# Blocked (two-level) scan of the S5 chunk states on the vector engine

A Trainium2 kernel in raw Bass, reviewed for correctness before it was run.

## The reference

~~~python
import math
import jax, jax.numpy as jnp
from jax import lax
import numpy as np
D_MODEL = 1024
BATCH = 1
SEQ = 512
DEPTH = 2
DEC_BATCH = 8
DEC_SEQ = 8
PAST_LEN = 2048
PAGE_SIZE = 128
N_MIXERS = 2
N_MLA_LAYERS = (DEPTH + N_MIXERS - 1) // N_MIXERS
N_SSM_LAYERS = DEPTH // N_MIXERS
N_HEADS = 16
D_NOPE = 64
D_ROPE = 32
D_V = 64
Q_LORA = 512
KV_LORA = 256
ROPE_THETA = 10000.0
Q_BLOCK = 128
D_IN_MLA = Q_LORA + KV_LORA + D_ROPE
GROUP_SIZE = 16
N_GROUPS = D_MODEL // GROUP_SIZE
STATE_DIM = 64
DT_MIN = 1e-3
DT_MAX = 1e-1
D_FF = 4 * D_MODEL
EPS = 1e-6
kernel_name = "hybrid_mla_s5_decoder_step"
def _rmsnorm(x, g):
    xf = x.astype(jnp.float32)
    y = xf * lax.rsqrt(jnp.mean(xf * xf, axis=-1, keepdims=True) + EPS)
    return (y * g.astype(jnp.float32)).astype(x.dtype)
def _rope_tables(pos):
    half = D_ROPE // 2
    inv = ROPE_THETA ** (-jnp.arange(half, dtype=jnp.float32) / half)
    ang = pos.astype(jnp.float32)[:, None] * inv[None, :]
    return jnp.cos(ang), jnp.sin(ang)
def _apply_rope(x, cos, sin):
    half = D_ROPE // 2
    xf = x.astype(jnp.float32)
    x1, x2 = xf[..., :half], xf[..., half:]
    return jnp.concatenate([x1 * cos - x2 * sin, x2 * cos + x1 * sin], axis=-1).astype(x.dtype)
def _mla_project(h, pos, w_in, g_q, g_kv, w_q_up):
    B, L, _ = h.shape
    proj = h @ w_in
    c_q = _rmsnorm(proj[..., :Q_LORA], g_q)
    c_kv = _rmsnorm(proj[..., Q_LORA:Q_LORA + KV_LORA], g_kv)
    k_pe = proj[..., Q_LORA + KV_LORA:]
    q = (c_q @ w_q_up).reshape(B, L, N_HEADS, D_NOPE + D_ROPE)
    cos, sin = _rope_tables(pos)
    q_nope = q[..., :D_NOPE]
    q_pe = _apply_rope(q[..., D_NOPE:], cos[:, None, :], sin[:, None, :])
    k_pe = _apply_rope(k_pe, cos, sin)
    return q_nope, q_pe, c_kv, k_pe
def _mla_prompt(h, w_in, g_q, g_kv, w_q_up, w_kv_up, w_o):
    B, L, _ = h.shape
    pos = jnp.arange(L, dtype=jnp.int32)
    q_nope, q_pe, c_kv, k_pe = _mla_project(h, pos, w_in, g_q, g_kv, w_q_up)
    kv = (c_kv @ w_kv_up).reshape(B, L, N_HEADS, D_NOPE + D_V)
    k_nope, v = kv[..., :D_NOPE], kv[..., D_NOPE:]
    scale = (D_NOPE + D_ROPE) ** -0.5
    outs = []
    for blk in range(L // Q_BLOCK):
        q0, q1 = blk * Q_BLOCK, (blk + 1) * Q_BLOCK
        s = (jnp.einsum('bqhn,bkhn->bhqk', q_nope[:, q0:q1], k_nope[:, :q1])
             + jnp.einsum('bqhd,bkd->bhqk', q_pe[:, q0:q1], k_pe[:, :q1])).astype(jnp.float32) * scale
        mask = pos[q0:q1, None] >= pos[None, :q1]
        p = jax.nn.softmax(jnp.where(mask, s, -jnp.inf), axis=-1).astype(v.dtype)
        outs.append(jnp.einsum('bhqk,bkhv->bqhv', p, v[:, :q1]))
    o = jnp.concatenate(outs, axis=1).reshape(B, L, N_HEADS * D_V)
    return o @ w_o, c_kv, k_pe
def _mla_sample(h, ckv_pool, kpe_pool, page_table, w_in, g_q, g_kv, w_q_up, w_kv_up, w_o):
    B, L, _ = h.shape
    past = page_table.shape[1] * PAGE_SIZE
    pos = past + jnp.arange(L, dtype=jnp.int32)
    q_nope, q_pe, c_kv, k_pe = _mla_project(h, pos, w_in, g_q, g_kv, w_q_up)
    w_kv = w_kv_up.reshape(KV_LORA, N_HEADS, D_NOPE + D_V)
    w_uk, w_uv = w_kv[..., :D_NOPE], w_kv[..., D_NOPE:]
    q_lat = jnp.einsum('bqhn,rhn->bqhr', q_nope, w_uk)
    ckv_past = ckv_pool[page_table].reshape(B, past, KV_LORA)
    kpe_past = kpe_pool[page_table].reshape(B, past, D_ROPE)
    scale = (D_NOPE + D_ROPE) ** -0.5
    s_past = (jnp.einsum('bqhr,bkr->bhqk', q_lat, ckv_past)
              + jnp.einsum('bqhd,bkd->bhqk', q_pe, kpe_past)).astype(jnp.float32) * scale
    s_new = (jnp.einsum('bqhr,bkr->bhqk', q_lat, c_kv)
             + jnp.einsum('bqhd,bkd->bhqk', q_pe, k_pe)).astype(jnp.float32) * scale
    causal = jnp.tril(jnp.ones((L, L), dtype=bool))
    s = jnp.concatenate([s_past, jnp.where(causal, s_new, -jnp.inf)], axis=-1)
    p = jax.nn.softmax(s, axis=-1).astype(c_kv.dtype)
    o_lat = (jnp.einsum('bhqk,bkr->bqhr', p[..., :past], ckv_past)
             + jnp.einsum('bhqk,bkr->bqhr', p[..., past:], c_kv))
    o = jnp.einsum('bqhr,rhv->bqhv', o_lat, w_uv).reshape(B, L, N_HEADS * D_V)
    return o @ w_o, c_kv, k_pe
def _s5(h, h0_re, h0_im, a_re, a_im, log_dt, b_re, b_im, c_re, c_im, d, w_glu):
    B, L, D = h.shape
    a = lax.complex(a_re.astype(jnp.float32), a_im.astype(jnp.float32))
    dta = jnp.exp(log_dt.astype(jnp.float32))[:, None] * a
    a_bar = jnp.exp(dta)
    b = lax.complex(b_re.astype(jnp.float32), b_im.astype(jnp.float32))
    b_bar = ((a_bar - 1.0) / a)[..., None] * b
    u = h.astype(jnp.float32).reshape(B, L, N_GROUPS, GROUP_SIZE)
    bu = jnp.einsum('blgs,gps->blgp', u.astype(jnp.complex64), b_bar)
    a_seq = jnp.broadcast_to(a_bar, bu.shape)
    def combine(e1, e2):
        a1, x1 = e1
        a2, x2 = e2
        return a2 * a1, a2 * x1 + x2
    _, states = lax.associative_scan(combine, (a_seq, bu), axis=1)
    if h0_re is not None:
        h0 = lax.complex(h0_re.astype(jnp.float32), h0_im.astype(jnp.float32))
        t = jnp.arange(1, L + 1, dtype=jnp.float32)
        decay = jnp.exp(t[:, None, None] * dta)
        states = states + decay[None] * h0[:, None]
    c = lax.complex(c_re.astype(jnp.float32), c_im.astype(jnp.float32))
    y = jnp.real(jnp.einsum('gsp,blgp->blgs', c, states)).reshape(B, L, D)
    y = (y + d.astype(jnp.float32) * h.astype(jnp.float32)).astype(h.dtype)
    g = jax.nn.gelu(y)
    ab = g @ w_glu
    out = ab[..., :D] * jax.nn.sigmoid(ab[..., D:])
    final = states[:, -1]
    return out, jnp.real(final), jnp.imag(final)
def _mlp(h, w1, w2):
    z = jax.nn.relu(h @ w1)
    return (z * z) @ w2
def setup_inputs(seed: int = 0) -> dict:
    key = jax.random.key(seed)
    ks = jax.random.split(key, 32)
    f32 = jnp.float32
    n_pages = PAST_LEN // PAGE_SIZE
    n_used = DEC_BATCH * n_pages
    n_phys = n_used + n_used // 4
    nrm = lambda k, shape, s: jax.random.normal(k, shape, f32) * s
    perm = jax.random.permutation(ks[0], n_phys)
    page_table = perm[:n_used].reshape(DEC_BATCH, n_pages).astype(jnp.int32)
    n_idx = jnp.arange(STATE_DIM, dtype=f32)
    return {
        "x_prompt": nrm(ks[1], (BATCH, SEQ, D_MODEL), 1.0),
        "x_sample": nrm(ks[2], (DEC_BATCH, DEC_SEQ, D_MODEL), 1.0),
        "cache_ckv": nrm(ks[3], (N_MLA_LAYERS, n_phys, PAGE_SIZE, KV_LORA), 1.0),
        "cache_kpe": nrm(ks[4], (N_MLA_LAYERS, n_phys, PAGE_SIZE, D_ROPE), 1.0),
        "state_ssm_re": nrm(ks[5], (N_SSM_LAYERS, DEC_BATCH, N_GROUPS, STATE_DIM), 0.5),
        "state_ssm_im": nrm(ks[6], (N_SSM_LAYERS, DEC_BATCH, N_GROUPS, STATE_DIM), 0.5),
        "page_table": page_table,
        "norm_mix": 1.0 + nrm(ks[7], (DEPTH, D_MODEL), 0.02),
        "norm_mlp": 1.0 + nrm(ks[8], (DEPTH, D_MODEL), 0.02),
        "norm_final": 1.0 + nrm(ks[9], (D_MODEL,), 0.02),
        "mla_w_in": nrm(ks[10], (N_MLA_LAYERS, D_MODEL, D_IN_MLA), D_MODEL ** -0.5),
        "mla_q_norm": 1.0 + nrm(ks[11], (N_MLA_LAYERS, Q_LORA), 0.02),
        "mla_kv_norm": 1.0 + nrm(ks[12], (N_MLA_LAYERS, KV_LORA), 0.02),
        "mla_w_q_up": nrm(ks[13], (N_MLA_LAYERS, Q_LORA, N_HEADS * (D_NOPE + D_ROPE)), Q_LORA ** -0.5),
        "mla_w_kv_up": nrm(ks[14], (N_MLA_LAYERS, KV_LORA, N_HEADS * (D_NOPE + D_V)), KV_LORA ** -0.5),
        "mla_w_o": nrm(ks[15], (N_MLA_LAYERS, N_HEADS * D_V, D_MODEL), (N_HEADS * D_V) ** -0.5),
        "ssm_a_re": -0.5 + nrm(ks[16], (N_SSM_LAYERS, N_GROUPS, STATE_DIM), 0.01),
        "ssm_a_im": math.pi * n_idx + nrm(ks[17], (N_SSM_LAYERS, N_GROUPS, STATE_DIM), 0.01),
        "ssm_log_dt": jax.random.uniform(ks[18], (N_SSM_LAYERS, N_GROUPS), f32, math.log(DT_MIN), math.log(DT_MAX)),
        "ssm_b_re": nrm(ks[19], (N_SSM_LAYERS, N_GROUPS, STATE_DIM, GROUP_SIZE), (2 * GROUP_SIZE) ** -0.5),
        "ssm_b_im": nrm(ks[20], (N_SSM_LAYERS, N_GROUPS, STATE_DIM, GROUP_SIZE), (2 * GROUP_SIZE) ** -0.5),
        "ssm_c_re": nrm(ks[21], (N_SSM_LAYERS, N_GROUPS, GROUP_SIZE, STATE_DIM), (2 * STATE_DIM) ** -0.5),
        "ssm_c_im": nrm(ks[22], (N_SSM_LAYERS, N_GROUPS, GROUP_SIZE, STATE_DIM), (2 * STATE_DIM) ** -0.5),
        "ssm_d": nrm(ks[23], (N_SSM_LAYERS, D_MODEL), 1.0),
        "ssm_w_glu": nrm(ks[24], (N_SSM_LAYERS, D_MODEL, 2 * D_MODEL), D_MODEL ** -0.5),
        "mlp_w1": nrm(ks[25], (DEPTH, D_MODEL, D_FF), D_MODEL ** -0.5),
        "mlp_w2": nrm(ks[26], (DEPTH, D_FF, D_MODEL), D_FF ** -0.5),
    }
def reference(x_prompt, x_sample, cache_ckv, cache_kpe, state_ssm_re, state_ssm_im, page_table,
              norm_mix, norm_mlp, norm_final, mla_w_in, mla_q_norm, mla_kv_norm, mla_w_q_up,
              mla_w_kv_up, mla_w_o, ssm_a_re, ssm_a_im, ssm_log_dt, ssm_b_re, ssm_b_im, ssm_c_re,
              ssm_c_im, ssm_d, ssm_w_glu, mlp_w1, mlp_w2):
    xp, xs = x_prompt, x_sample
    p_ckv, p_kpe, p_re, p_im = [], [], [], []
    s_ckv, s_kpe, s_re, s_im = [], [], [], []
    for i in range(DEPTH):
        j = i // N_MIXERS
        hp = _rmsnorm(xp, norm_mix[i])
        hs = _rmsnorm(xs, norm_mix[i])
        if i % N_MIXERS == 0:
            w = (mla_w_in[j], mla_q_norm[j], mla_kv_norm[j], mla_w_q_up[j], mla_w_kv_up[j], mla_w_o[j])
            op, ckv_p, kpe_p = _mla_prompt(hp, *w)
            osm, ckv_s, kpe_s = _mla_sample(hs, cache_ckv[j], cache_kpe[j], page_table, *w)
            p_ckv.append(ckv_p); p_kpe.append(kpe_p)
            s_ckv.append(ckv_s); s_kpe.append(kpe_s)
        else:
            w = (ssm_a_re[j], ssm_a_im[j], ssm_log_dt[j], ssm_b_re[j], ssm_b_im[j],
                 ssm_c_re[j], ssm_c_im[j], ssm_d[j], ssm_w_glu[j])
            op, re_p, im_p = _s5(hp, None, None, *w)
            osm, re_s, im_s = _s5(hs, state_ssm_re[j], state_ssm_im[j], *w)
            p_re.append(re_p); p_im.append(im_p)
            s_re.append(re_s); s_im.append(im_s)
        xp = xp + op
        xs = xs + osm
        xp = xp + _mlp(_rmsnorm(xp, norm_mlp[i]), mlp_w1[i], mlp_w2[i])
        xs = xs + _mlp(_rmsnorm(xs, norm_mlp[i]), mlp_w1[i], mlp_w2[i])
    y_prompt = _rmsnorm(xp, norm_final)
    y_sample = _rmsnorm(xs, norm_final)
    return (y_prompt, y_sample,
            jnp.stack(p_ckv), jnp.stack(p_kpe), jnp.stack(p_re), jnp.stack(p_im),
            jnp.stack(s_ckv), jnp.stack(s_kpe), jnp.stack(s_re), jnp.stack(s_im))
_drawn_inputs = setup_inputs
def setup_inputs(seed=0):
    import zlib
    import numpy as np
    out = dict(_drawn_inputs(seed))
    spreads = {}
    factors = {'norm_final': 22.813,
     'mla_q_norm': 8.0,
     'mla_kv_norm': 2.991,
     'ssm_a_re': 45.904,
     'norm_mlp': 3.376,
     'ssm_c_re': 8.0,
     'ssm_c_im': 8.0}
    for name, (base, spread) in spreads.items():
        noise = np.random.default_rng([zlib.crc32(name.encode()), seed]).standard_normal(out[name].shape)
        drawn = base * np.exp(spread * noise) if base else spread * noise
        out[name] = __import__('jax').numpy.asarray(drawn.astype(out[name].dtype))
    for name, factor in factors.items():
        out[name] = (out[name] * factor).astype(out[name].dtype)
    return out
~~~

## The kernel before

This version passed the check below.

Parts that the change does not touch are left out, as marked.

~~~python
from contextlib import ExitStack
import math
import concourse.bass as bass
from concourse import mybir
from concourse.alu_op_type import AluOpType as ALU
F32 = mybir.dt.float32
F32R = mybir.dt.float32r
I32 = mybir.dt.int32
ACT = mybir.ActivationFunctionType
AX = mybir.AxisListType
ds = bass.ds
P = 128
D = 1024
KT = D // P
SEQ, DEC_B, DEC_Q = 512, 8, 8
NS = DEC_B * DEC_Q
N = SEQ + NS
HALF = N // 2
HEADS, NOPE, ROPE, DV = 16, 64, 32, 64
QL_D, KV_D = 512, 256
HD = NOPE + ROPE
SCALE = HD ** -0.5
PAIRS = HEADS // 2
BLK = SEQ // P
PAGES, PAGE = 16, 128
PAST = PAGES * PAGE
FF = 4 * D
EPS = 1e-6
NEG = -1e30
GROUPS, GS, ST = 64, 16, 64
GP = GROUPS // 2
T = 8
NC = N // T
PC = SEQ // T
QC = 4
RAW = 4
CUT = 2
HI, LO = 0, 1
PASSES = ((HI, (HI, LO)), (LO, (HI,)))
V_MIX, V_MLP, V_FIN, V_Q, V_KV, V_D = 0, 16, 32, 40, 44, 46
VROWS = 54
CREDIT = 1
class Tally:
    def __init__(self, sem):
        self.sem, self.n, self.i, self.stride, self.k = sem, 0, None, 0, 0
    def add(self, k=1):
        if self.i is None:
            self.n += k
        else:
            self.k += k
    def now(self, back=0):
        if self.i is None:
            return self.n - back
        return self.i * self.stride + (self.n + self.k - back)
    def enter(self, i, stride):
        self.i, self.stride, self.k = i, stride, 0
    def leave(self, count):
        assert self.k == self.stride, (self.k, self.stride)
        self.n += count * self.stride
        self.i = None
def build(nc, I, O):
    ctx = ExitStack()
    with ctx:
        def sb(name, shape, dt=F32):
            return ctx.enter_context(nc.sbuf_tensor(name, shape, dt))
        def sem(name):
            return ctx.enter_context(nc.semaphore(name))
        def sb_with_parts(name, shape, parts_shape, parts_dt):
            base = (nc.sbuf_base + 31) // 32 * 32
            whole = sb(name, shape)
            return whole, nc.alloc_sbuf_tensor_at(name + "_parts", parts_shape, parts_dt, offset=base)
        arena, zR = sb_with_parts("arena", [P, 18432], [P, FF // P // 2, 2, N], F32R)
        side, hR = sb_with_parts("side", [P, 2 * KT * N], [P, KT, 2, N], F32R)
        xT = sb("xT", [P, KT, N])
        hT = sb("hT", [P, KT, N])
        wraw = sb("wraw", [P, RAW, 8, P])
        wR = sb("wR", [P, CUT, 2, 8, P], F32R)
        yblk = sb("yblk", [P, 2, T, P])
        ident = sb("ident", [P, P])
        ones = sb("ones", [P, P])
# ... lines 81 to 84 left out
        vecs = sb("vecs", [P, VROWS])
        sq = sb("sq", [P, 2, N])
        kpR = sb("kpR", [P, N])
        acc = sb("acc", [P, N])
        rstd = sb("rstd", [P, N])
        tmpa = sb("tmpa", [P, 2, N])
        a8 = sb("a8", [P, 3, GP])
        stat = sb("stat", [P, 32])
        ptab = sb("ptab", [1, DEC_B * PAGES], I32)
# ... lines 94 to 100 left out
        QL = view(2 * 1024).rearrange("p (r n) -> p r n", r=2)
        QPE = view(1024)
        OLT = view(2 * 1024).rearrange("p (r b n) -> p r b n", r=2, b=DEC_B)
        CN = view(2048).rearrange("p (b n) -> p b n", b=DEC_B)
        KP = view(2 * PAGES * ROPE).rearrange("p (a g n) -> p a g n", a=2, g=PAGES)
# ... lines 106 to 109 left out
        V = view(BLK * P).rearrange("p (t n) -> p t n", t=BLK)
        wq = view(4 * 2 * P).rearrange("p (k h n) -> p k h n", k=4, h=2)
        wkv = view(2 * 2 * P).rearrange("p (r c h n) -> p r c h n", r=2, c=2, h=2)
        ukT = view(4 * P).rearrange("p (a n) -> p a n", a=4)
        prob = view(2 * SEQ).rearrange("p (a n) -> p a n", a=2)
        probT = view(2 * SEQ).rearrange("p (a t n) -> p a t n", a=2, t=BLK)
        offset[0] = mark
        SW = PAST + DEC_Q
        S = view(2 * SW).rearrange("p (a n) -> p a n", a=2)
        PT = view(PAST).rearrange("p (g n) -> p g n", g=PAGES)
        PTN = view(P)
        cT = view(2 * 2 * 256).rearrange("p (a r n) -> p a r n", a=2, r=2)
        kpT = view(2 * 256).rearrange("p (a n) -> p a n", a=2)
        QLb = view(2 * 256).rearrange("p (a r n) -> p a r n", a=2, r=2)
        QPb = view(2 * P).rearrange("p (a n) -> p a n", a=2)
        OLn = view(256)
        pages = side[:, 0:8192].rearrange("p (a g n) -> p a g n", a=2, g=PAGES)
        kpeN = sq[:, 0, 0:NS]
        kpeNat = sq[:, 1, 0:(BLK + 1) * ROPE].rearrange("p (t n) -> p t n", n=ROPE)
        ckvNat = tmpa[:, :, 0:512].rearrange("p a (t n) -> p a t n", t=2)
        wkvf = wraw[:, 0:4, :, :].rearrange("p a k n -> p (a k n)").rearrange("p (r n) -> p r n", r=2)
        hid = sq
        offset[0] = 0
        xnat = view((BLK + 1) * D).rearrange("p (t n) -> p t n", n=D)
        nat = view(30 * P).rearrange("p (a n) -> p a n", a=30)
        PW = view(20 * GP).rearrange("p (a q) -> p a q", a=20)
        Bn = view(2 * GP * GS).rearrange("p (a q i) -> p a q i", a=2, q=GP)
        Cn = view(2 * 8 * ST).rearrange("p (a t n) -> p a t n", a=2, t=8)
        Cp = view(2 * GP * GS).rearrange("p (a q i) -> p a q i", a=2, q=GP)
        bb = view(2 * QC * GS).rearrange("p (a q i) -> p a q i", a=2, q=QC)
        Y = view(2 * QC * P).rearrange("p (a q n) -> p a q n", a=2, q=QC)
        CA = view(2 * QC * 9 * GS).rearrange("p (a q k o) -> p a q k o", a=2, q=QC, k=9)
        tm = view(4 * QC * 9 * GS).rearrange("p (a n) -> p a n", a=4)
        offset[0] = 0
        view = lambda n: (offset.__setitem__(0, offset[0] + n), side[:, offset[0] - n:offset[0]])[1]
        bstc = view(2 * QC * P).rearrange("p (a q n) -> p a q n", a=2, q=QC)
        kdc = view(2 * QC * P).rearrange("p (q a n) -> p q a n", a=2, q=QC)
        vrow = view(P)
        offset[0] = 0
        view = in_arena
        U = view(GROUPS * NC).rearrange("p (g c) -> p g c", g=GROUPS)
        Z = view(NC * 2 * GP).rearrange("p (c a q) -> p c a q", a=2, q=GP)
        XF = view((DEC_B + 1) * 2 * GP).rearrange("p (c a q) -> p c a q", a=2, q=GP)
        BC = view(2 * GP * P).rearrange("p (a q n) -> p a q n", a=2, q=GP)
        MI = side[:, 0:8192].rearrange("p (g n) -> p g n", g=GROUPS)
        h0n = yblk[:, 0, 0:4, :]
        XG = tmpa[:, 0, :].rearrange("p (a c q) -> p a c q", a=2, q=GP)
        bank01 = ctx.enter_context(nc.psum_tensor("bank01", [P, 2, 512], F32))
        bank23 = ctx.enter_context(nc.psum_tensor("bank23", [P, 2, 512], F32))
        bank45 = ctx.enter_context(nc.psum_tensor("bank45", [P, 2, 512], F32))
        bank6 = ctx.enter_context(nc.psum_tensor("bank6", [P, 512], F32))
        bank7 = ctx.enter_context(nc.psum_tensor("bank7", [P, 512], F32))
        pair = [bank01, bank23]
        BSTD = nc.dram_tensor("s5_in_to_state", (P, 2, GP, P), F32, kind="Internal").ap()
        CSD = nc.dram_tensor("s5_state_to_out", (P, 2, GP, P), F32, kind="Internal").ap()
        KD = nc.dram_tensor("s5_lag_kernels", (GROUPS, GS, P), F32, kind="Internal").ap()
        HDR = nc.dram_tensor("s5_input", (D, T, NC), F32, kind="Internal").ap()
        ones_set = sem("ones_set")
        waited = sem("waited")
        const_in = sem("const_in")
        x_in = sem("x_in")
        s5_in = sem("s5_in")
        vec_done = sem("vec_done")
        vec_sb = sem("vec_sb")
        w_loaded = [sem(f"w_loaded{s}") for s in range(RAW)]
        w_hi = sem("w_hi")
        w_lo = sem("w_lo")
        blk_done = sem("blk_done")
        h_hi, h_lo = sem("h_hi"), sem("h_lo")
        z_hi, z_lo = sem("z_hi"), sem("z_lo")
        tile_done = sem("tile_done")
        tile_free = sem("tile_free")
        sq_ready = sem("sq_ready")
        sq_used = sem("sq_used")
        ss_done = sem("ss_done")
        var_ready = sem("var_ready")
        rstd_ready = sem("rstd_ready")
        h_ready = sem("h_ready")
        z_ready = sem("z_ready")
        sig_ready = sem("sig_ready")
        x_new = sem("x_new")
        dstep = sem("dstep")
        dprep = sem("dprep")
        astep = sem("astep")
        kpe_raw = sem("kpe_raw")
        nat_done, nat_sb, nat_out = sem("nat_done"), sem("nat_sb"), sem("nat_out")
        hw_in, hw_swap = sem("hw_in"), sem("hw_swap")
        q_done, qn_sb, qr_sb = sem("q_done"), sem("qn_sb"), sem("qr_sb")
        k_done, k_sb, v_done, v_sb = sem("k_done"), sem("k_sb"), sem("v_done"), sem("v_sb")
        uk_done, uk_sb, ql_done, ql_sb = sem("uk_done"), sem("uk_sb"), sem("ql_done"), sem("ql_sb")
        s_done, nm_ready, p_exp, p_sb = sem("s_done"), sem("nm_ready"), sem("p_exp"), sem("p_sb")
# ... lines 201 to 216 left out
        hd_out, u_in, mi_zero, mi_in, bst_in, cs_in, h0_in = (
            sem("hd_out"), sem("u_in"), sem("mi_zero"), sem("mi_in"), sem("bst_in"), sem("cs_in"),
            sem("h0_in"))
        xs_done, xs_sb, h0_done, z_state = sem("xs_done"), sem("xs_sb"), sem("h0_done"), sem("z_state")
        h0_sb = sem("h0_sb")
        yc_done, yc_sb, yb_done, yb_sb, g_sb = (sem("yc_done"), sem("yc_sb"), sem("yb_done"),
# ... lines 223 to 226 left out
        B_A = 0
        B_B = B_A + 7
        B_MLP = [B_B + 8, B_B + 8 + 64 + 16]
        B_GLU = B_MLP[0] + 64
        B_END = B_MLP[1] + 64
        T_X, T_A = 0, 8
        T_B = T_A + 7
        T_MLP = [T_B + 8, T_B + 8 + 48 + 16]
        T_GLU = T_MLP[0] + 48
        T_OUT = T_MLP[1] + 48
        R_A, R_B, R_MLP, R_GLU, R_END = 0, 8, [16, 32], 24, 40
# ... lines 238 to 246 left out
        def row(t, m):
            if isinstance(m, int):
                return t[:, m, :]
            return t[:, ds(m, 1), :].rearrange("p o n -> p (o n)")
        def part_of(t, m, which):
            if isinstance(m, int):
                return t[:, m, which, :]
            return t[:, ds(m, 1), which, :].rearrange("p o n -> p (o n)")
        w_in = I["mla_w_in"][0].rearrange("(k p) n -> p k n", p=P)
        w_qup = I["mla_w_q_up"][0].rearrange("(k p) n -> p k n", p=P)
# ... lines 257 to 261 left out
        def col(w, k0, m):
            return w[:, k0:k0 + 8, m * P:(m + 1) * P] if isinstance(m, int) else w[:, k0:k0 + 8, ds(m * P, P)]
        def apart(eng):
            eng.sem_inc(waited, 1)
        block = ctx.enter_context(nc.Block())
        @block.sync
        def _(sp):
            def load_block(n, src, slot=None):
                slot = n % RAW if slot is None else slot
                sp.wait_ge(w_hi, n - RAW + 1)
                sp.wait_ge(w_lo, n - RAW + 1)
# ... lines 273 to 277 left out
            sp.dma_start(nmask[:, :], I["c_nmask"]).then_inc(const_in, 16)
            at = 0
            for name, k in (("norm_mix", 16), ("norm_mlp", 16), ("norm_final", 8), ("mla_q_norm", 4),
                            ("mla_kv_norm", 2), ("ssm_d", 8)):
                a = I[name]
                if len(a.shape) == 2:
                    a = a.rearrange("a b -> (a b)")
                sp.dma_start(vrow[at:at + k, :], a.rearrange("(k p) -> k p", p=P)).then_inc(const_in, 16)
                at += k
            sp.dma_start(ptab[:, :], I["page_table"].rearrange("a b -> (a b)").rearrange("(o n) -> o n", o=1))\
                .then_inc(tab_in, 16)
            sp.dma_start(xnat[:, 0:BLK, :], I["x_prompt"][0].rearrange("(t p) n -> p t n", p=P)).then_inc(x_in, 16)
            sp.dma_start(xnat[0:NS, BLK, :], I["x_sample"].rearrange("b q n -> (b q) n")).then_inc(x_in, 16)
            for m in range(4):
                sp.dma_start(wraw[:, m, :, :], col(w_in, 0, m)).then_inc(w_loaded[m], 16)
            flat = lambda a: a[0].rearrange("g p -> (g p)").rearrange("(q n) -> q n", n=P)
            sp.dma_start(nat[0:GP, 0, :], flat(I["ssm_a_re"])).then_inc(s5_in, 16)
            sp.dma_start(nat[0:GP, 1, :], flat(I["ssm_a_im"])).then_inc(s5_in, 16)
            sp.dma_start(nat[0:GP, 2, 0:2], I["ssm_log_dt"][0].rearrange("(q a) -> q a", a=2)).then_inc(s5_in, 16)
            for a, part in enumerate(("re", "im")):
                sp.dma_start(Bn[:, a, :, :], I[f"ssm_b_{part}"][0].rearrange("g p i -> (g p) i")
                             .rearrange("(q n) i -> n q i", n=P)).then_inc(s5_in, 16)
# ... lines 300 to 311 left out
            def pair_weights(p):
                for h in range(2):
                    sp.dma_start(wq[:, :, h, 0:HD], w_qup[:, :, ds(p * (2 * HD) + h * HD, HD)]).then_inc(hw_in, 16)
                for r in range(2):
                    for c in range(2):
# ... lines 317 to 384 left out
        def _(pool):
# ... lines 386 to 388 left out
            with pool.Fori(0, GP // QC) as c:
                pool.wait_ge(yt_sb, c + 1 + CREDIT)
                apart(pool)
                pool.dma_start(BSTD[:, :, ds(c * QC, QC), :], bstc[:, :, :, :]).then_inc(prep_out, 16)
                pool.wait_ge(ca_ready, c + 1 + CREDIT)
                apart(pool)
# ... lines 395 to 402 left out
                pool.sem_inc(prep_left, 1)
            def rest_of(n0, mask=None):
                for k in range(KT):
                    pool.wait_ge(h_hi, n0 + k + 1)
# ... lines 407 to 427 left out
            def fix_queries(b, par):
                pool.tensor_copy(QLb[:, par, :, :], QL[:, :, b * P:(b + 1) * P] if isinstance(b, int) else
                                 QL[:, :, ds(b * P, P)]).then_inc(qb_ready, 1)
                pool.tensor_copy(QPb[0:ROPE, par, :], QPE[0:ROPE, b * P:(b + 1) * P] if isinstance(b, int) else
                                 QPE[0:ROPE, ds(b * P, P)]).then_inc(qb_ready, 1)
            for par in range(2):
                fix_queries(par, par)
# ... lines 435 to 440 left out
            def rest_of_hidden(i):
                for half in range(2):
                    z0 = 32 * i + 16 * half
                    with pool.Fori(0, 8) as it:
                        for s in range(2):
# ... lines 446 to 448 left out
                            pool.tensor_tensor(part_of(zR, m, LO), hid[:, s, :], part_of(zR, m, HI).bitcast(F32),
                                               ALU.subtract).then_inc(z_lo, 1)
            rest_of(R_MLP[0])
            rest_of_hidden(0)
# ... lines 453 to 463 left out
            for a, part in enumerate(("re", "im")):
                pool.dma_start(O[f"sample_ssm_{part}"][0].rearrange("b g p -> (b g p)")
                               .rearrange("(t m n) -> m t n", m=P, n=P),
                               tmpa[:, 1, a * 256:a * 256 + 256].rearrange("p (t n) -> p t n", t=2)).then_inc(out_sem, 16)
                pool.dma_start(O[f"prompt_ssm_{part}"][0, 0].rearrange("g p -> (g p)").rearrange("(q n) -> q n", n=P),
                               sq[0:GP, 0, a * P:a * P + P]).then_inc(out_sem, 16)
            rest_of(R_GLU)
            rest_of(R_MLP[1])
# ... lines 472 to 481 left out
        def _(pe):
            for s in (t_done, pv_done, sc_done, dt_done, ov_done, olt_done, uk_done, kd_done):
                pe.sem_inc(s, CREDIT)
            def transpose(out, in_, rows=None):
                k = in_.shape[0]
                b = in_.base_partition()
# ... lines 488 to 528 left out
            def sum_squares(n, q_end):
# ... lines 530 to 533 left out
                ins.then_inc(ss_done, 1)
            def block_mm(n, bank, tokens, first, last, s=None, m=slice(0, P)):
                s = n % CUT if s is None else s
                pe.wait_ge(w_hi, n + 1)
# ... lines 538 to 579 left out
            def unit_scores(U_, h, blk):
# ... lines 581 to 583 left out
                pe.matmul(bank[:, 0:n], qT[0:HD, h, blk * P:(blk + 1) * P], kT[0:HD, h, 0:n],
                          start=True, stop=False)
                pe.matmul(bank[:, blk * P:n], ident[:, :], cmask[:, :], start=False, stop=True).then_inc(s_done, 1)
            def unit_turn(U_, blk):
                pe.wait_ge(p_sb, U_ + 1)
# ... lines 589 to 689 left out
            def values(b, par):
# ... lines 691 to 709 left out
                new = CN[0:DEC_Q, b, :] if isinstance(b, int) else CN[0:DEC_Q, ds(b, 1), :].rearrange("p o n -> p (o n)")
                pe.matmul(bank23[:, 0, 0:256], PTN[0:DEC_Q, :], new, start=False, stop=True).then_inc(ov_done, 1)
                pe.wait_ge(ol_sb, b + 1)
                for r in range(2):
# ... lines 714 to 783 left out
            pe.wait_ge(mi_in, 16 * T)
            pe.wait_ge(z_state, 1)
            def chunk_outputs(k):
                banks = pair[k % 2]
# ... lines 788 to 837 left out
        def _(act):
# ... lines 839 to 851 left out
            for k in range(KT):
# ... lines 853 to 856 left out
                if k >= 2:
                    act.wait_ge(sq_used, k - 1)
                act.activation(sq[:, k % 2, :], xT[:, k, :], ACT.Square).then_inc(sq_ready, 1)
            act.wait_ge(s5_in, 16 * 7)
            act.activation(nat[0:GP, 2, 2:4], nat[0:GP, 2, 0:2], ACT.Exp).then_inc(aprep, 1)
# ... lines 862 to 874 left out
            with act.Fori(0, GP // QC) as c:
# ... lines 876 to 880 left out
                copy(kdc[0:GS, :, 1, :], bank23[0:GS, 1, :].rearrange("p (q n) -> p q n", q=QC)).then_inc(kd_sb, 1)
            def cut_block(n, raw=None, place=None):
                raw = n % RAW if raw is None else raw
                place = n % CUT if place is None else place
# ... lines 885 to 889 left out
            def cut_tokens(n0, ready, r0):
                for k in range(KT):
                    act.wait_ge(ready, r0 + k + 1 if r0 is not None else 1)
                    act.activation(hR[:, k, HI, :], hT[:, k, :], ACT.Copy).then_inc(h_hi, 1)
            root(0)
# ... lines 895 to 897 left out
            for m in range(6):
# ... lines 899 to 902 left out
                src = pair[(T_A + m) % 2][:, :, 0:HALF]
                act.activation(halves(sq[:, n % 2, :]), src, ACT.Square).then_inc(sq_ready, 1)
                copy(halves(cqT[:, m, :] if m < 4 else ckvT[:, m - 4, :]), src).then_inc(tile_free, 1)
            root(1)
# ... lines 907 to 988 left out
            def mlp(i):
                for half in range(2):
# ... lines 991 to 1004 left out
                    def down(it):
                        for j in range(2):
# ... lines 1007 to 1011 left out
                            if half == 1:
                                act.wait_ge(tile_free, it * 2 + (t0 + j + 1))
                                act.wait_ge(sq_used, it * 2 + (q0 + j - 1))
                                act.activation(sq[:, j, :], row(xT, it * 2 + j), ACT.Square).then_inc(sq_ready, 1)
                    final = (i, half) == (1, 1)
                    with act.Fori(0, 4 - final) as it:
# ... lines 1018 to 1022 left out
            for m in range(KT):
                cut_block(B_B + m + 1)
                act.wait_ge(tile_free, T_B + m + 1)
                act.wait_ge(sq_used, Q_MLP0 + m - 1)
                act.activation(sq[:, m % 2, :], xT[:, m, :], ACT.Square).then_inc(sq_ready, 1)
            root(3)
            cut_tokens(R_MLP[0], h_ready, H_MLP0)
# ... lines 1030 to 1047 left out
            act.wait_ge(f_done, 1)
            copy(tmpa[:, 1, 0:512], bank7[:, :]).then_inc(f_sb, 1)
            copy(sq[0:GP, 0, 0:2 * P], bank6[0:GP, 0:2 * P]).then_inc(f_sb, 1)
            for k in range(KT):
                if k + 1 < KT:
# ... lines 1053 to 1058 left out
            for m in range(KT):
# ... lines 1060 to 1067 left out
                act.wait_ge(sq_used, Q_MLP1 + m - 1)
                act.activation(sq[:, m % 2, :], xT[:, m, :], ACT.Square).then_inc(sq_ready, 1)
            root(5)
            cut_tokens(R_MLP[1], h_ready, H_MLP1)
# ... lines 1072 to 1081 left out
        def _(dve):
# ... lines 1083 to 1085 left out
            def own(ins):
                step.add()
                return ins.then_inc(dstep, 1)
            def settle():
                dve.wait_ge(dstep, step.now())
            tt = dve.tensor_tensor
            def clear_acc():
                own(dve.memset(acc[:, :], 0.0))
                settle()
            def add_square(n, place):
                dve.wait_ge(sq_ready, n + 1)
                dve.wait_ge(sq_used, n)
                tt(acc[:, :], acc[:, :], sq[:, place, :], ALU.add).then_inc(sq_used, 1)
            def norm(n, width, tiles, src, dst, v, by_token=False):
                dve.wait_ge(ss_done, n + 1)
                own(dve.tensor_scalar(halves(rstd[:, :]), bank45[:, :, 0:HALF], 1.0 / width, EPS, ALU.mult, ALU.add))
# ... lines 1102 to 1104 left out
                for k in range(tiles):
# ... lines 1106 to 1110 left out
                    dve.scalar_tensor_tensor(out=out, in0=x, scalar=vecs[:, v + k:v + k + 1], in1=r,
                                             op0=ALU.mult, op1=ALU.mult).then_inc(h_ready, 1)
            def cut_rest(n, raw=None, place=None):
                raw = n % RAW if raw is None else raw
                place = n % CUT if place is None else place
# ... lines 1116 to 1185 left out
            dve.wait_ge(c_sb, 1)
            def complex_product(out_re, out_im, xr, xi, yr, yi, shape, neg):
                n = 1
                for d in shape:
# ... lines 1190 to 1204 left out
            with dve.Fori(0, GP // QC) as c:
# ... lines 1206 to 1221 left out
                dve.tensor_scalar(bb[:, 1].rearrange("p q i -> p (q i)"), bb[:, 1].rearrange("p q i -> p (q i)"),
                                  1.0, None, ALU.mult).then_inc(y_ready, 1)
                complex_product(flat(CA[:, 0]), flat(CA[:, 1]), pw(0, 9, GS), pw(1, 9, GS), c_(0), c_(1),
                                (QC, 9, GS), True).then_inc(ca_ready, 1)
# ... lines 1226 to 1241 left out
            bank = pair[(T_A + 6) % 2]
            own(tt(halves(tmpa[64:96, 0, :]), bank[64:96, :, 0:HALF], halves(ropek[64:96, :]), ALU.mult))
            tt(halves(tmpa[64:96, 1, :]), bank[96:128, :, 0:HALF], halves(ropek[96:128, :]), ALU.mult)\
                .then_inc(tile_free, 1)
            settle()
            dve.wait_ge(tile_free, T_B)
            own(tt(kpR[64:96, :], tmpa[64:96, 0, :], tmpa[64:96, 1, :], ALU.add))
            settle()
            for h in range(2):
# ... lines 1251 to 1260 left out
            def unit_scale(U_, blk):
# ... lines 1262 to 1265 left out
                settle()
                dve.tensor_scalar(prob[:, b, 0:n], prob[:, b, 0:n], stat[:, 4 + b:5 + b], None, ALU.mult)\
                    .then_inc(p_sb, 1)
            with dve.Fori(0, PAIRS) as p:
                step.enter(p, 4 + 8)
                for h in range(2):
                    dve.wait_ge(q_done, p * 2 + (h + 1))
                    own(tt(halves(tmpa[64:96, 0, :]), pair[h][64:96, :, 0:HALF], halves(ropeq[64:96, :]), ALU.mult))
                    own(tt(halves(tmpa[64:96, 1, :]), pair[h][96:128, :, 0:HALF], halves(ropeq[96:128, :]), ALU.mult))
                    settle()
                    tt(qT[64:96, h, :], tmpa[64:96, 0, :], tmpa[64:96, 1, :], ALU.add).then_inc(qr_sb, 1)
                    dve.wait_ge(qr_sb, p * 2 + (h + 1))
                dve.wait_ge(v_done, p + 1)
                dve.tensor_copy(V[:, :, :].rearrange("p t n -> p (t n)"), bank45[:, 1, :]).then_inc(v_sb, 1)
                for h in range(2):
                    dve.tensor_copy(QPE[0:ROPE, :].rearrange("p (t h) -> p t h", h=HEADS)[:, :, ds(p * 2 + h, 1)],
                                    qT[64:96, h, SEQ:N].unsqueeze(2)).then_inc(ql_sb, 1)
                dve.wait_ge(ql_done, p + 1)
                for h in range(2):
                    dve.tensor_copy(QL[:, :, :].rearrange("p r (t h) -> p r t h", h=HEADS)[:, :, :, ds(p * 2 + h, 1)],
                                    bank7[:, 2 * h * NS:(2 * h + 2) * NS].rearrange("p (r t o) -> p r t o", r=2, o=1))\
                        .then_inc(ql_sb, 1)
                unit_max(p * 8, 0)
                for u in range(8):
                    if u + 1 < 8:
                        unit_max(p * 8 + (u + 1), (u + 1) % 4)
                    unit_scale(p * 8 + u, u % 4)
                step.leave(PAIRS)
            def keys_turned(b, par, g):
                dve.wait_ge(ct_done, b * 8 + (g + 1))
# ... lines 1296 to 1309 left out
            def values(b, par):
# ... lines 1311 to 1314 left out
                dve.wait_ge(olt_done, b + CREDIT)
                dve.tensor_scalar(OLn[:, :], bank23[:, 0, 0:256], stat[:, 28 + par:29 + par], None, ALU.mult)\
                    .then_inc(ol_sb, 1)
                dve.wait_ge(olt_done, b + 1 + CREDIT)
                out = OLT[:, :, b, :] if isinstance(b, int) else OLT[:, :, ds(b, 1), :].rearrange("p r o n -> p r (o n)")
                dve.tensor_copy(out, bank23[:, 1, 0:256].rearrange("p (r n) -> p r n", r=2)).then_inc(olt_sb, 1)
            scores(0, 0)
            with dve.Fori(0, DEC_B // 2 - 1) as i:
                scores(i * 2 + 1, 1)
                values(i * 2, 0)
# ... lines 1325 to 1327 left out
            values(DEC_B - 2, 0)
            values(DEC_B - 1, 1)
            def residual(m, j):
                x = row(xT, m)
                tt(halves(x), halves(x), pair[j][:, :, 0:HALF], ALU.add).then_inc(tile_free, 1)
            def mlp(i):
                for half in range(2):
                    n0, t0, z0 = B_MLP[i] + 32 * half, T_MLP[i] + 24 * half, 32 * i + 16 * half
                    with dve.Fori(0, 4) as it:
                        for s in range(4):
                            n = it * 4 + (n0 + s)
                            cut_rest(n + 1, (n0 + s + 1) % RAW, (n0 + s + 1) % CUT)
                            dve.wait_ge(tile_free, it * 4 + (t0 + s + 1))
                            dve.wait_ge(z_lo, it * 4 + max(z0 + s - 1, 0) + CREDIT)
                            tt(hid[:, s % 2, :], tmpa[:, s % 2, :], tmpa[:, s % 2, :], ALU.mult).then_inc(z_ready, 1)
                    n0, t0 = n0 + 16, t0 + 16
                    q0 = (Q_MIX1, Q_FIN)[i]
                    if half == 1:
                        clear_acc()
                    def down(it):
                        for j in range(2):
                            for c in range(2):
                                n = it * 4 + (n0 + 2 * j + c)
                                if isinstance(n, int) and n + 1 == B_END:
                                    continue
                                cut_rest(n + 1, (n0 + 2 * j + c + 1) % RAW, (n0 + 2 * j + c + 1) % CUT)
                            dve.wait_ge(blk_done, it * 4 + (n0 + 2 * j + 2))
                            residual(it * 2 + j, (t0 + j) % 2)
                            if half == 1:
                                add_square(it * 2 + (q0 + j), j)
                    final = (i, half) == (1, 1)
                    with dve.Fori(0, 4 - final) as it:
                        down(it)
                    if final:
                        down(3)
            clear_acc()
            cut_rest(B_B)
            for m in range(KT):
                cut_rest(B_B + m + 1)
                dve.wait_ge(blk_done, B_B + m + 1)
                residual(m, (T_B + m) % 2)
                add_square(Q_MLP0 + m, m % 2)
            norm(3, D, KT, xT, hT, V_MLP)
            mlp(0)
            norm(4, D, KT, xT, hT, V_MIX + 8, by_token=True)
            own(dve.memset(Z[:, 0, :, :], 0.0))
            dve.wait_ge(h0_done, 1)
            dve.tensor_copy(Z[:, PC:NC, :, :].rearrange("p b a q -> p a b q"),
                            bank6[:, :].rearrange("p (a b q) -> p a b q", a=2, b=DEC_B)).then_inc(h0_sb, 1)
            dve.wait_ge(xs_sb, 11)
            settle()
            ts = yblk[:, 1, 0, 0:P].rearrange("p (a q) -> p a q", q=GP)
            with dve.Fori(0, PC - 1) as c:
                step.enter(c, 6)
                z = Z[:, ds(c, 1), :, :].rearrange("p o a q -> p (o a) q")
                nxt = Z[:, ds(c + 1, 1), :, :].rearrange("p o a q -> p (o a) q")
                own(tt(ts[:, 0:2, :], a8[:, 0:2, :], z, ALU.mult))
                own(tt(ts[:, 2, :], a8[:, 2, :], z[:, 1, :], ALU.mult))
                own(tt(ts[:, 3, :], a8[:, 2, :], z[:, 0, :], ALU.mult))
                settle()
                own(tt(ts[:, 0:2, :], ts[:, 0:2, :], nxt, ALU.add))
                settle()
                own(tt(nxt[:, 0, :], ts[:, 0, :], ts[:, 2, :], ALU.subtract))
                own(tt(nxt[:, 1, :], ts[:, 1, :], ts[:, 3, :], ALU.add))
                settle()
                step.leave(PC - 1)
            own(dve.memset(ts[:, 0:1, 0:1], 0.0)).wait_ge(dstep, 0) if False else None
            dve.tensor_copy(ts[:, 0, :], a8[:, 0, :]).then_inc(z_state, 1)
            M = DEC_B + 1
            last = Z[:, PC - 1:NC, :, :]
            w = yblk[:, 1, 1:6, :].rearrange("p t n -> p (t n)")[:, 0:2 * M * GP].rearrange("p (a c q) -> p a c q", a=2, q=GP)
            bc = lambda a: a8[:, a, :].unsqueeze(1).to_broadcast([P, M, GP])
            for a in range(2):
                own(tt(XG[:, a], last[:, :, a, :], bc(0), ALU.mult))
                own(tt(w[:, a], last[:, :, 1 - a, :], bc(2), ALU.mult))
            settle()
            for a in range(2):
                own(tt(XG[:, a], XG[:, a], XF[:, :, a, :], ALU.add))
            settle()
            own(tt(XG[:, 0], XG[:, 0], w[:, 0], ALU.subtract))
            own(tt(XG[:, 1], XG[:, 1], w[:, 1], ALU.add))
            settle()
            dve.tensor_copy(rstd[:, 0:1], a8[:, 0, 0:1]).then_inc(f_ready, 1)
            dve.wait_ge(hd_out, 16 * 8)
            for k in range(KT):
                dve.wait_ge(yb_done, k + 1)
                dve.scalar_tensor_tensor(out=halves(hT[:, k, :]), in0=halves(hT[:, k, :]),
                                         scalar=vecs[:, V_D + k:V_D + k + 1], in1=bank45[:, :, 0:HALF],
                                         op0=ALU.mult, op1=ALU.add).then_inc(yb_sb, 1)
            clear_acc()
            for m in range(KT):
                g = tmpa[:, m % 2, :]
                cut_rest(B_GLU + 2 * m + 1)
                cut_rest(B_GLU + 2 * m + 2)
                dve.wait_ge(sig_ready, m + 1)
                tt(halves(g), halves(g), pair[T_GLU % 2][:, :, 0:HALF], ALU.mult).then_inc(tile_free, 2)
                dve.wait_ge(tile_free, T_GLU + 2 * m + 2)
                x = xT[:, m, :].rearrange("p (c s) -> p s c", s=T)
                tt(x, x, g.rearrange("p (s c) -> p s c", s=T), ALU.add).then_inc(x_new, 1)
                add_square(Q_MLP1 + m, m % 2)
            norm(5, D, KT, xT, hT, V_MLP + 8)
            mlp(1)
            norm(6, D, KT, xT, hT, V_FIN)
_INS = ["x_prompt", "x_sample", "cache_ckv", "cache_kpe", "state_ssm_re", "state_ssm_im", "page_table",
        "norm_mix", "norm_mlp", "norm_final", "mla_w_in", "mla_q_norm", "mla_kv_norm", "mla_w_q_up",
        "mla_w_kv_up", "mla_w_o", "ssm_a_re", "ssm_a_im", "ssm_log_dt", "ssm_b_re", "ssm_b_im", "ssm_c_re",
        "ssm_c_im", "ssm_d", "ssm_w_glu", "mlp_w1", "mlp_w2"]
_OUTS = [("y_prompt", (1, SEQ, D)), ("y_sample", (DEC_B, DEC_Q, D)),
         ("prompt_ckv", (1, 1, SEQ, KV_D)), ("prompt_kpe", (1, 1, SEQ, ROPE)),
         ("prompt_ssm_re", (1, 1, GROUPS, ST)), ("prompt_ssm_im", (1, 1, GROUPS, ST)),
         ("sample_ckv", (1, DEC_B, DEC_Q, KV_D)), ("sample_kpe", (1, DEC_B, DEC_Q, ROPE)),
         ("sample_ssm_re", (1, DEC_B, GROUPS, ST)), ("sample_ssm_im", (1, DEC_B, GROUPS, ST))]
def constants():
    import numpy as np
    half = ROPE // 2
    pos = np.concatenate([np.arange(SEQ), PAST + np.tile(np.arange(DEC_Q), DEC_B)]).astype(np.float32)
    inv = np.float32(10000.0) ** (-np.arange(half, dtype=np.float32) / np.float32(half))
    ang = inv[:, None] * pos[None, :]
    cos, sin = np.cos(ang), np.sin(ang)
    rope = np.concatenate([cos, cos, -sin, sin]).astype(np.float32)
    q, k = np.arange(P)[:, None], np.arange(P)[None, :]
    return {
        "c_ident": np.eye(P, dtype=np.float32),
        "c_ropeq": (rope * np.float32(SCALE)).astype(np.float32),
        "c_ropek": rope,
        "c_cmask": np.where(q >= k, 0.0, NEG).astype(np.float32),
        "c_nmask": np.where(q // HEADS >= np.arange(DEC_Q)[None, :], 0.0, NEG).astype(np.float32),
    }
def kernel(**inputs):
    import numpy as np
    import concourse.bacc as bacc
    from concourse.bass_utils import run_bass_kernel_spmd
    nc = bacc.Bacc("TRN2", target_bir_lowering=False, num_devices=1)
    arrays, ins, outs = {}, {}, {}
    for name, a in [(n, inputs[n]) for n in _INS] + list(constants().items()):
        a = np.ascontiguousarray(a)
        arrays[f"in_{name}"] = a
        ins[name] = nc.dram_tensor(f"in_{name}", a.shape, mybir.dt.from_np(a.dtype), kind="ExternalInput").ap()
    for name, shape in _OUTS:
        outs[name] = nc.dram_tensor(f"out_{name}", shape, F32, kind="ExternalOutput").ap()
# ... lines 1468 to 1471 left out
~~~

## The change

The 63-step serial recurrence over the prompt's chunk states is replaced by a scan in spans of eight chunks. Powers one to eight of the per-chunk transition are built by doubling into `E`. All eight spans are scanned locally side by side, the span ends are then chained with the eighth power, and the carry into each span is added to its other seven states with wide operations. The aim is far fewer dependent vector instructions, with the same final `Z`.

~~~diff
--- before.py
+++ after.py
@@ -31,8 +31,10 @@
 GP = GROUPS // 2
 T = 8
 NC = N // T
 PC = SEQ // T
+SPAN = 8
+SPANS = PC // SPAN
 QC = 4
 RAW = 4
 CUT = 2
 HI, LO = 0, 1
@@ -151,8 +153,9 @@
         Z = view(NC * 2 * GP).rearrange("p (c a q) -> p c a q", a=2, q=GP)
         XF = view((DEC_B + 1) * 2 * GP).rearrange("p (c a q) -> p c a q", a=2, q=GP)
         BC = view(2 * GP * P).rearrange("p (a q n) -> p a q n", a=2, q=GP)
         MI = side[:, 0:8192].rearrange("p (g n) -> p g n", g=GROUPS)
+        E = side[:, 8192:8192 + 2 * SPAN * GP].rearrange("p (a j q) -> p a j q", a=2, q=GP)
         h0n = yblk[:, 0, 0:4, :]
         XG = tmpa[:, 0, :].rearrange("p (a c q) -> p a c q", a=2, q=GP)
         bank01 = ctx.enter_context(nc.psum_tensor("bank01", [P, 2, 512], F32))
         bank23 = ctx.enter_context(nc.psum_tensor("bank23", [P, 2, 512], F32))
@@ -1369,31 +1372,75 @@
                 add_square(Q_MLP0 + m, m % 2)
             norm(3, D, KT, xT, hT, V_MLP)
             mlp(0)
             norm(4, D, KT, xT, hT, V_MIX + 8, by_token=True)
+            for a in range(2):
+                own(dve.tensor_copy(E[:, a, 0, :], a8[:, 2 * a, :]))
+            settle()
+            for n in (1, 2, 4):
+                shape = [P, n, GP]
+                tv = [yblk[:, 1, j, 0:n * GP].rearrange("p (j q) -> p j q", q=GP) for j in range(4)]
+                top = lambda a: E[:, a, n - 1:n, :].to_broadcast(shape)
+                low = lambda a: E[:, a, 0:n, :]
+                for j, (x, y) in enumerate(((0, 0), (1, 1), (0, 1), (1, 0))):
+                    own(tt(tv[j], top(x), low(y), ALU.mult))
+                settle()
+                own(tt(E[:, 0, n:2 * n, :], tv[0], tv[1], ALU.subtract))
+                own(tt(E[:, 1, n:2 * n, :], tv[2], tv[3], ALU.add))
+                settle()
             own(dve.memset(Z[:, 0, :, :], 0.0))
             dve.wait_ge(h0_done, 1)
             dve.tensor_copy(Z[:, PC:NC, :, :].rearrange("p b a q -> p a b q"),
                             bank6[:, :].rearrange("p (a b q) -> p a b q", a=2, b=DEC_B)).then_inc(h0_sb, 1)
             dve.wait_ge(xs_sb, 11)
             settle()
-            ts = yblk[:, 1, 0, 0:P].rearrange("p (a q) -> p a q", q=GP)
-            with dve.Fori(0, PC - 1) as c:
-                step.enter(c, 6)
-                z = Z[:, ds(c, 1), :, :].rearrange("p o a q -> p (o a) q")
-                nxt = Z[:, ds(c + 1, 1), :, :].rearrange("p o a q -> p (o a) q")
-                own(tt(ts[:, 0:2, :], a8[:, 0:2, :], z, ALU.mult))
-                own(tt(ts[:, 2, :], a8[:, 2, :], z[:, 1, :], ALU.mult))
-                own(tt(ts[:, 3, :], a8[:, 2, :], z[:, 0, :], ALU.mult))
-                settle()
-                own(tt(ts[:, 0:2, :], ts[:, 0:2, :], nxt, ALU.add))
-                settle()
-                own(tt(nxt[:, 0, :], ts[:, 0, :], ts[:, 2, :], ALU.subtract))
-                own(tt(nxt[:, 1, :], ts[:, 1, :], ts[:, 3, :], ALU.add))
-                settle()
-                step.leave(PC - 1)
-            own(dve.memset(ts[:, 0:1, 0:1], 0.0)).wait_ge(dstep, 0) if False else None
-            dve.tensor_copy(ts[:, 0, :], a8[:, 0, :]).then_inc(z_state, 1)
+            Z1 = Z[:, 1:PC + 1, :, :].rearrange("p (s j) a q -> p s j a q", j=SPAN)
+            Z0 = Z[:, 0:PC, :, :].rearrange("p (s j) a q -> p s j a q", j=SPAN)
+            temps = yblk[:, 1, :, :].rearrange("p t n -> p (t n)")
+            def advance(z, nxt, power, spans):
+                n = spans * 2 * GP
+                shape = [P, spans, 2, GP]
+                tv = lambda j: temps[:, j * 512:j * 512 + n].rearrange("p (s a q) -> p s a q", a=2, q=GP)
+                e = lambda a: E[:, a, power - 1, :].unsqueeze(1).unsqueeze(1).to_broadcast(shape)
+                own(tt(tv(0), e(0), z, ALU.mult))
+                own(tt(tv(1), e(1), z, ALU.mult))
+                settle()
+                own(tt(tv(0), tv(0), nxt, ALU.add))
+                settle()
+                own(tt(nxt[:, :, 0, :], tv(0)[:, :, 0, :], tv(1)[:, :, 1, :], ALU.subtract))
+                own(tt(nxt[:, :, 1, :], tv(0)[:, :, 1, :], tv(1)[:, :, 0, :], ALU.add))
+                settle()
+            at = lambda j: Z1[:, :, ds(j, 1), :, :].rearrange("p s o a q -> p s (o a) q")
+            with dve.Fori(0, SPAN - 2) as j:
+                step.enter(j, 5)
+                advance(at(j), at(j + 1), 1, SPANS)
+                step.leave(SPAN - 2)
+            advance(Z1[:, 0:SPANS - 1, SPAN - 2], Z1[:, 0:SPANS - 1, SPAN - 1], 1, SPANS - 1)
+            end = lambda s: Z[:, ds(s * SPAN, 1), :, :]
+            with dve.Fori(1, SPANS - 1) as s:
+                step.enter(s, 5)
+                advance(end(s), end(s + 1), SPAN, 1)
+                step.leave(SPANS - 2)
+            big = [tmpa.rearrange("p a n -> p (a n)"), sq.rearrange("p a n -> p (a n)"), temps]
+            for j0, j1 in ((0, 4), (4, SPAN - 1)):
+                shape = [P, SPANS - 1, j1 - j0, GP]
+                tv = [t[:, 0:shape[1] * shape[2] * GP].rearrange("p (s j q) -> p s j q", j=j1 - j0, q=GP) for t in big]
+                e = lambda a: E[:, a, j0:j1, :].unsqueeze(1).to_broadcast(shape)
+                carry = lambda a: Z0[:, 1:SPANS, 0:1, a, :].to_broadcast(shape)
+                z = lambda a: Z1[:, 1:SPANS, j0:j1, a, :]
+                own(tt(tv[0], e(0), carry(0), ALU.mult))
+                own(tt(tv[1], e(1), carry(1), ALU.mult))
+                own(tt(tv[2], e(0), carry(1), ALU.mult))
+                settle()
+                own(tt(z(0), z(0), tv[0], ALU.add))
+                own(tt(z(1), z(1), tv[2], ALU.add))
+                settle()
+                own(tt(z(0), z(0), tv[1], ALU.subtract))
+                own(tt(tv[0], e(1), carry(0), ALU.mult))
+                settle()
+                own(tt(z(1), z(1), tv[0], ALU.add))
+                settle()
+            dve.tensor_copy(temps[:, 0:GP], a8[:, 0, :]).then_inc(z_state, 1)
             M = DEC_B + 1
             last = Z[:, PC - 1:NC, :, :]
             w = yblk[:, 1, 1:6, :].rearrange("p t n -> p (t n)")[:, 0:2 * M * GP].rearrange("p (a c q) -> p a c q", a=2, q=GP)
             bc = lambda a: a8[:, a, :].unsqueeze(1).to_broadcast([P, M, GP])
~~~

## The check

The check is the build for the chip, then a run in the instruction-level simulator with its race detector on. The run must end, and the outputs must be finite and agree with the reference within bounds. The ways it can end:

A. it passes
B. a data race: two accesses to the same memory (SBUF, PSUM or DRAM) that nothing orders, a PSUM bank conflict among them
C. a semaphore race: a wait that different increments can meet, or an increment or clear that is not ordered with a wait and can change what the wait sees
D. deadlock or hang: instructions wait on each other for ever, whether the build finds the cycle, the simulator stops, or the run times out
E. NaN or inf turns up in an output or on the way
F. wrong values: finite, but they differ from the reference by more than the check allows
G. a read of memory that was never written or still holds another tile's data, or an access out of bounds
H. the build refuses the kernel: no space, an operand or instruction that the hardware rules do not allow, or a check of the builder such as low-precision accumulation
I. the chip stops the program with an error

## The review, before the run

**Least trusted place: the step count in the span-end loop.** `settle()` waits for `dstep >= step.now()`. Inside a loop, `Tally.now` returns `self.i * self.stride + (self.n + self.k - back)`. That formula holds only if the loop variable is the number of trips already completed, so the loop must start at 0. Every other `step.enter` in view sits in a `Fori(0, ...)`.

The new loop is `with dve.Fori(1, SPANS - 1) as s: step.enter(s, 5)`. Let N be the value of `dstep` on entry, equal to `step.n`.
- In the first trip `s` is 1. `advance` issues two `own(tt(...))` products, so `dstep` reaches N+2.
- The first `settle()` then waits for 1·5 + N + 2 = N+7.
- The only increments of `dstep` come from `own` on the vector engine itself, and the next ones stand behind this wait. Nothing can supply the missing five.

`step.leave(SPANS - 2)` adds 6·5 = 30, which is right for six trips, and its assertion `k == stride` holds (2+1+2 = 5). The builder therefore has nothing to object to. The vector engine stops here, `z_state` is never incremented, PE stays at `pe.wait_ge(z_state, 1)`, and the rest of the kernel waits behind it.

**Can something fail earlier?**
- First loop: `Fori(0, SPAN - 2)` with stride 5 and six trips is counted correctly. The single `advance` after it is outside any loop and also counts correctly.
- Indices: `Z1` covers Z[1..64], and Z[64] is a sample state. The loop writes at most `at(6)`, and the separate call takes only spans 0 to 6, so Z[64] is untouched. The end loop would write Z[16] to Z[56], and the carry pass Z[8s+1] to Z[8s+7] for s = 1..7.
- Algebra: `E[..., j]` holds power j+1, and doubling over n = 1, 2, 4 fills slots 1 to 7. `a8[:, 0]` is real and `a8[:, 2]` imaginary, as the old code used them. The complex signs are right in `advance` and in the carry pass.
- Space: `E` ends at 8192+512 = 8704 of 9216 words in `side`, above `MI`. `advance` uses 2·512 = 1024 words of `temps`, exactly its size. The carry temporaries need 7·4·32 = 896, within 1152, 1152 and 1024.
- `E` over `hR[:, 7]`: PE's last MLP reads precede its `ss_done`, which `norm(4, ...)` waits for. The clearing of `MI` is not shown; its named range stops at 8192.
- `tmpa` and `sq`: their MLP uses precede the same `ss_done`. The later ACT copies into them wait for `f_done`, which should follow `f_ready`.
- `yblk[:, 1]` was already vector scratch here; `h0n` lies in `yblk[:, 0]`.
- Same-engine dependences: products, sums and in-place updates are separated by `settle()`. Within an unsettled pair, neither instruction writes what the other reads or writes.
- `Z` inputs: `dve.wait_ge(xs_sb, 11)` still precedes the first read of the chunk contributions.
- Operand shapes: at most three free dimensions after the partition, as in existing calls such as `complex_product` over `(QC, 9, GS)`.
- Numerics: transition powers decay, so underflow to zero is harmless.

A smaller build risk is `tmpa.rearrange(...)` and `sq.rearrange(...)` called directly on tensor handles. Visible code slices handles before rearranging them.

Chances: A 3%, B 2%, C 1%, D 88%, E 0.5%, F 1%, G 0.5%, H 3.5%, I 0.5%.

Forecast: D

## The result

The version deadlocked.

~~~text
DeadlockException: Deadlock detected!
simulate(): machine quiescent with 48 timeline(s) still parked — deadlock:
  core 0 I-10755: parked on SemWait { wait: SyncWait { sync_type: semaphore, id: 129, ant_name: Some("dstep"), wait_mode: sem_ge_reg, wait_value: None, wait_reg: Some("DVE_tmp_9873") }, receive_overhead_ns: 11 }
  core 0 I-10771: parked on DeviceAcquire { device: Engine { engine: Activation, component: WAIT_STAGE }, role: OTHER, parts: DeviceParts { mask: 65535, mode: 0 } }
  core 0 I-1824: parked on SemWait { wait: SyncWait { sync_type: semaphore, id: 111, ant_name: Some("w_hi"), wait_mode: sem_ge_reg, wait_value: None, wait_reg: Some("SP_tmp_1821") }, receive_overhead_ns: 0 }
  core 0 I-2330: parked on SemWait { wait: SyncWait { sync_type: semaphore, id: 217, ant_name: Some("f_sb"), wait_mode: sem_ge_imm, wait_value: Some(2), wait_reg: None }, receive_overhead_ns: 8 }
  core 0 I-5555: parked on DeviceAcquire { device: Engine { engine: PE, component: WAIT_STAGE }, role: OTHER, parts: DeviceParts { mask: 65535, mode: 0 } }
  core 0 I-5555: parked on SemWait { wait: SyncWait { sync_type: semaphore, id: 208, ant_name: Some("z_state"), wait_mode: sem_ge_imm, wait_value: Some(1), wait_reg: None }, receive_overhead_ns: 29 }
  core 0 I-5556: parked on DeviceAcquire { device: Engine { engine: PE, component: WAIT_STAGE }, role: OTHER, parts: DeviceParts { mask: 65535, mode: 0 } }
  core 0 I-5557: parked on DeviceAcquire { device: Engine { engine: PE, component: WAIT_STAGE }, role: OTHER, parts: DeviceParts { mask: 65535, mode: 0 } }
  core 0 I-5558: parked on DeviceAcquire { device: Engine { engine: PE, component: WAIT_STAGE }, role: OTHER, parts: DeviceParts { mask: 65535, mode: 0 } }
  core 0 I-5559: parked on DeviceAcquire { device: Engine { engine: PE, component: WAIT_STAGE }, role: OTHER, parts: DeviceParts { mask: 65535, mode: 0 } }
  core 0 I-5560: parked on DeviceAcquire { device: Engine { engine: PE, component: WAIT_STAGE }, role: OTHER, parts: DeviceParts { mask: 65535, mode: 0 } }
  core 0 I-5561: parked on DeviceAcquire { device: Engine { engine: PE, component: WAIT_STAGE }, role: OTHER, parts: DeviceParts { mask: 65535, mode: 0 } }
  core 0 I-5562: parked on DeviceAcquire { device: Engine { engine: PE, component: WAIT_STAGE }, role: OTHER, parts: DeviceParts { mask: 65535, mode: 0 } }
  core 0 I-5563: parked on DeviceAcquire { device: Engine { engine: PE, component: ISSUE_QUEUE }, role: OTHER, parts: DeviceParts { mask: 65535, mode: 0 } }
[cut]
~~~

## The repair

A later version passed the same check. Against the failing version:

~~~diff
--- before.py
+++ after.py
@@ -1410,21 +1410,21 @@
                 own(tt(nxt[:, :, 1, :], tv(0)[:, :, 1, :], tv(1)[:, :, 0, :], ALU.add))
                 settle()
             at = lambda j: Z1[:, :, ds(j, 1), :, :].rearrange("p s o a q -> p s (o a) q")
             with dve.Fori(0, SPAN - 2) as j:
                 step.enter(j, 5)
                 advance(at(j), at(j + 1), 1, SPANS)
                 step.leave(SPAN - 2)
             advance(Z1[:, 0:SPANS - 1, SPAN - 2], Z1[:, 0:SPANS - 1, SPAN - 1], 1, SPANS - 1)
             end = lambda s: Z[:, ds(s * SPAN, 1), :, :]
-            with dve.Fori(1, SPANS - 1) as s:
+            with dve.Fori(0, SPANS - 2) as s:
                 step.enter(s, 5)
-                advance(end(s), end(s + 1), SPAN, 1)
+                advance(end(s + 1), end(s + 2), SPAN, 1)
                 step.leave(SPANS - 2)
             big = [tmpa.rearrange("p a n -> p (a n)"), sq.rearrange("p a n -> p (a n)"), temps]
             for j0, j1 in ((0, 4), (4, SPAN - 1)):
                 shape = [P, SPANS - 1, j1 - j0, GP]
                 tv = [t[:, 0:shape[1] * shape[2] * GP].rearrange("p (s j q) -> p s j q", j=j1 - j0, q=GP) for t in big]
                 e = lambda a: E[:, a, j0:j1, :].unsqueeze(1).to_broadcast(shape)
                 carry = lambda a: Z0[:, 1:SPANS, 0:1, a, :].to_broadcast(shape)
                 z = lambda a: Z1[:, 1:SPANS, j0:j1, a, :]
                 own(tt(tv[0], e(0), carry(0), ALU.mult))
~~~

## Why

**The fault.** These lines of the change disagree about where counting starts:

`with dve.Fori(1, SPANS - 1) as s:`
`step.enter(s, 5)`

`Tally.enter` stores the loop variable, and inside a loop `now` returns `self.i * self.stride + (self.n + self.k - back)`. The formula reads the loop variable as the number of trips already finished. That is true only of a loop that starts at 0.

**The arithmetic.** Let N be the count of `dstep` increments before the loop; its value depends on lines left out.

- First trip: `s` is 1 and no trip is finished.
- `advance` issues two products through `own`, so the real count can reach N+2.
- The first `settle()` asks for 1·5 + N + 2 = N+7.
- The five missing increments belong to a trip 0 that does not exist. In the code shown, `dstep` rises only through `own`, on the vector engine.

The next `own` comes after the wait in program order, so the vector engine waits for increments that stand behind its own wait.

**How the message comes about.** In vector-engine order, the span-end loop comes first, then the carry pass, then the copy with `.then_inc(z_state, 1)`. The stuck wait is in the loop, so `z_state` is never raised. PE stands at `pe.wait_ge(z_state, 1)`, which matches I-5555, and the PE instructions behind it wait for the engine.

I-10755 waits on `dstep` with its value in a register, `DVE_tmp_9873`. That fits a count computed from a loop variable. With PE held at `z_state`, the loops of this stretch that wait so are the span loop and the span-end loop. The `w_hi`, `f_sb` and Activation entries are other engines held up. Their links to PE or the vector engine run through left-out lines, and the message is cut.

The build raised nothing. `leave` checks only that the trip counted 5 steps (2+1+2), and `step.leave(SPANS - 2)` adds 6·5 = 30, right for six trips. Only the base of the waits inside the loop is wrong.

**The repair.** `Fori(0, SPANS - 2)` starts `s` at 0. The first trip's waits become N+2, N+3 and N+5, the second's N+7, N+8 and N+10, each met by increments already issued.

`advance(end(s + 1), end(s + 2), SPAN, 1)` moves the offset into the index. The six transfers are the same as before, Z[8] to Z[16] up to Z[48] to Z[56]. The `Fori` line removes the hang, and the index line keeps the result right. Without the index line the first step would go from Z[0] to Z[8] and Z[56] would not be updated (not run).

This is a cure: every wait remains and now names the count it needs. `step.enter(s - 1, 5)` in the old loop should serve as well, if the builder takes that expression (not run).

The powers in `E`, the local scan, the carry pass and the temporaries in `tmpa`, `sq` and `temps` have nothing to do with it. They are unchanged in the version that passed.

**Not settled.** The message as shown prints neither the register's value nor the count reached, and does not name the loop. The loop is pinned down by the repair, which touches nothing else; the first trip follows from the arithmetic alone.

## On a chip

Yes: the wait would never be met on a chip either, because the only further increments of `dstep` in the code shown come later on the same engine, so the kernel would hang until the execute timed out. This rests on the code and on the Trainium skill's "Debugging Trainium Hangs", which names unsatisfiable semaphore waits as a cause of kernel hangs; no chip run is shown.

## The review in hindsight

The forecast was right, for the right cause. The deciding step was to put the first loop value into `Tally.now`: "The first `settle()` then waits for 1·5 + N + 2 = N+7", against N+2 increments issued. Two further steps made it firm. Further increments were traced, in the code shown, only to the same engine behind the wait, and `leave` was checked and found unable to object, so a refusal by that assertion was ruled out.

The review also followed the stall to PE's `pe.wait_ge(z_state, 1)`, which the message confirms. Its small doubt about `tmpa.rearrange(...)` and `sq.rearrange(...)` on tensor handles was unfounded: the repaired version keeps both and passes. The `Z` positions, spaces and algebra it called safe are the same in the passing version; of the index expressions, only the one in the span-end loop is rewritten, for the same transfers.

## What to carry to other kernels

When a helper turns a loop variable into a semaphore count, check that the variable equals the number of finished trips; with a count of variable times stride, as here, a loop that starts at 1 with no trip finished before it makes the first wait too high by a whole stride. Work out the first wait of the first trip against the increments issued before it. A check that increments per trip equal the stride, and a correct total at the end, say nothing about the starting value. If the data needs an offset, put it in the index and keep the counting loop at 0.
